# A change to a kernel

A Trainium2 kernel in raw Bass. Each change is traced through the code before it is run; then its result is given, and at the end why.

## The inputs

From the reference program:

~~~python
D_MODEL = 1024
BATCH = 1
SEQ = 1024
DEPTH = 1
D_MIX = D_MODEL
C_CONV = D_MIX // 4
C_POOL = D_MIX // 4
C_ATTN = D_MIX - C_CONV - C_POOL
DIFF_HEADS = 4
DIFF_HEAD_DIM = C_ATTN // (2 * DIFF_HEADS)
CONV_WIDTH = 31
POOL_WINDOWS = (2, 4, 8, 16)
POOL_GROUP = C_POOL // len(POOL_WINDOWS)
N_IN = 2 * C_CONV + C_POOL + 3 * C_ATTN
N_EXPERT_GROUPS = 4
EXPERTS_PER_GROUP = 4
N_EXPERTS = N_EXPERT_GROUPS * EXPERTS_PER_GROUP
D_EXPERT = D_MODEL // 4
MOE_TOP_K = 2
ATTN_BLOCK = 128
NORM_EPS = 1e-6
DEPTH_2 = 2
PLE_DIM = 256
EPS = 1e-6
MLA_HEADS = 4
MLA_Q_RANK = 384
MLA_KV_RANK = 256
MLA_NOPE = 128
MLA_ROPE = 64
MLA_V = 128
MLA_WIDTH = MLA_HEADS * MLA_V
ROPE_THETA = 10000.0
Q_BLOCK = 128
GLA_HEADS = 4
GLA_DK = 64
GLA_DV = 128
GLA_WIDTH = GLA_HEADS * GLA_DV
GLA_GATE_RANK = 16
GLA_TAU = 16.0
GLA_CHUNK = 64
D_MIX_2 = MLA_WIDTH + GLA_WIDTH
D_IN = sum(IN_SPLITS)
_drawn_inputs = setup_inputs
def setup_inputs(seed=0):
    out = dict(first_inputs(seed))
    for name, value in second_inputs(seed + 1).items():
        if name != "x":
            out[name + "_2"] = value
    return out
def setup_inputs(seed=0):
    import zlib
    import numpy as np
    out = dict(_drawn_inputs(seed))
    spreads = {}
    factors = {'conv_b': 3.333,
     'conv_ln_g': 4.686,
     'conv_ln_b': 5.549,
     'conv_pw_b': 3.004,
     'pool_scale': 4.021,
     'q_norm_g': 4.034,
     'k_norm_g': 3.552,
     'attn_sub_norm_g': 2.822,
     'router_g_b': 7.978,
     'router_e_b': 8.0,
     'ln_mix_2': 3.304,
     'mla_q_norm_2': 8.0,
     'mla_kv_norm_2': 8.0,
     'gla_b_gate_fwd_2': 4.463,
     'gla_b_gate_bwd_2': 4.271,
     'gla_out_norm_2': 6.697,
     'ple_norm_2': 8.0,
     'final_norm_2': 2.791}
    for name, (base, spread) in spreads.items():
        noise = np.random.default_rng([zlib.crc32(name.encode()), seed]).standard_normal(out[name].shape)
        drawn = base * np.exp(spread * noise) if base else spread * noise
        out[name] = __import__('jax').numpy.asarray(drawn.astype(out[name].dtype))
    for name, factor in factors.items():
        out[name] = (out[name] * factor).astype(out[name].dtype)
    return out
~~~

## The kernel

This version passes the check below. Parts that the changes do not touch are left out, as marked.

~~~python
from contextlib import ExitStack
import numpy as np
import concourse.bass as bass
from concourse import mybir
F32 = mybir.dt.float32
F32R = mybir.dt.float32r
I32 = mybir.dt.int32
U32 = mybir.dt.uint32
ALU = mybir.AluOpType
ACT = mybir.ActivationFunctionType
AX = mybir.AxisListType
ds = bass.ds
P = 128
S = 1024
D = 1024
NT = S // P
KD = D // P
HALF = 512
EPS = 1e-6
TAPS = 31
# ... lines 21 to 25 left out
PADP = 16
# ... lines 27 to 37 left out
V_AG, V_FG, V_CB, V_LG, V_LB, V_PB, V_PS, V_QG, V_KG, V_SG, V_FR, V_CW = 0, 8, 16, 18, 20, 22, 24, 26, 27, 28, 29, 37
NV1 = V_CW + 2 * TAPS
L_MIX, L_PLE, L_QN, L_KVN, L_GB, L_GO = 0, 8, 16, 19, 21, 25
# ... lines 41 to 60 left out
    def link(self, ins):
        self.n += 1
        ins.then_inc(self.semaphore, 1)
        self.eng.wait_ge(self.semaphore, self.base + self.n)
def settle(eng, semaphore):
    eng.sem_inc(semaphore, 1)
def accumulate(pe, o, pairs):
    last = len(pairs) - 1
    for i, (l, r) in enumerate(pairs):
        mm = pe.matmul(o, l, r, start=(i == 0), stop=(i == last))
    return mm
def accumulate_split(pe, o, parts, before=None):
    last = len(parts) - 1
    for i, (lh, ll, rh, rl) in enumerate(parts):
# ... lines 75 to 78 left out
        mm = pe.matmul(o, ll, rh, start=False, stop=(i == last))
    return mm
def program(nc, A, out):
    ctx = ExitStack()
    with ctx:
# ... lines 84 to 90 left out
        H = sb("H", [P, NT, D])
        HT = sb("HT", [P, KD, S])
        MIX = sb("MIX", [P, KD, S])
# ... lines 94 to 96 left out
        xn = sb("xn", [P, 2, D])
# ... lines 98 to 128 left out
        ident = sb("ident", [P, P])
        ones = sb("ones", [P, P])
        vec1 = sb("vec1", [P, NV1])
# ... lines 132 to 134 left out
        eps = sb("eps", [P, 1])
# ... lines 136 to 139 left out
        rope_w = sb("rope", [P, S + PADP])
# ... lines 141 to 147 left out
        pwb = small[:, 256:512].rearrange("p (c n) -> p c n", c=2)
# ... lines 149 to 151 left out
        def bank(b, n=HALF, at=0):
            return ps[:, b, at:at + n]
# ... lines 154 to 161 left out
        MXf = MIX[:, :, :].rearrange("p k t -> p (k t)")
# ... lines 163 to 165 left out
            return flat[:, i * S:(i + n) * S]
        u_pad = Hf[:, 0:2108].rearrange("p (c t) -> p c t", c=2)
        y_cv = Hf[:, 2108:4156].rearrange("p (c t) -> p c t", c=2)
        sq_cv = Hf[:, 0:2048].rearrange("p (c t) -> p c t", c=2)
        sig_g = Hf[:, 2108:4156].rearrange("p (c t) -> p c t", c=2)
        p_pad = Hf[:, 4156:6236].rearrange("p (c t) -> p c t", c=2)
# ... lines 172 to 178 stand in the diff
        qn = X[:, 9216:10240].rearrange("p (b n) -> p b n", b=2)
        V1 = WFf.rearrange("p (t n) -> p t n", t=NT)
        sS = [[slot(HTf, i) for i in range(3)], [slot(HTf, i) for i in (3, 4)]]
        ATb = slot(HTf, 5, 2).rearrange("p (b k q) -> p b k q", b=2, k=8)
# ... lines 183 to 188 stand in the diff
        TURNS = [sum(b // 4 + 1 for _, b in BLOCKS[:g]) for g in range(NB + 1)]
        qsum = stat[:, 0:16].rearrange("p (b g) -> p b g", b=2)
        qrs = stat[:, 16:32].rearrange("p (b g) -> p b g", b=2)
        lam4 = stat[:, 32:40]
        sm = sb("sm", [P, 4, 16])
        cpw = xn[:, 0, 512:1024].rearrange("p (k n) -> p k n", k=2)
# ... lines 195 to 233 left out
        wd = MXf[:, 0:4096].rearrange("p (b k n) -> p b k n", b=2, k=2)
# ... lines 235 to 237 left out
        in_row = slot(MXf, 6, 2).rearrange("p (c n) -> p c n", c=16)
# ... lines 239 to 241 left out
        hg = MXf[:, 4096:6144].rearrange("p (b n) -> p b n", b=2)
        hg_step = MXf[:, 4096:6144].rearrange("p (b n k) -> p b k n", b=2, k=KD)
# ... lines 244 to 253 left out
        hgT = MXf[:, 6144:8192].rearrange("p (b k n) -> p b k n", b=2, k=KD)
# ... lines 255 to 262 left out
        ks, Asum, Af, Ab = (MIX[:, i, :] for i in range(4))
# ... lines 264 to 273 left out
        sq_kv = [xn[:, 1, :], slot(X, 8)]
# ... lines 275 to 280 left out
        p_tok = [a.rearrange("p (t c) -> p t c", t=NT) for a in (slot(X, 3, 2), slot(MXf, 0, 2))]
        wpp = [a.rearrange("p (c n) -> p c n", c=2) for a in (slot(X, 5, 2), slot(MXf, 2, 2))]
# ... lines 283 to 290 left out
        kr0 = xn[64:P, 1, :]
# ... lines 292 to 318 left out
        pool_chain, dve_chain, act_chain = sem("pool_chain"), sem("dve_chain"), sem("act_chain")
        b_w, b_ready, b_evac = sems("b_w", 3), sem("b_ready"), sems("b_evac", 2)
# ... lines 321 to 323 left out
        cv_dve, pool_d = sem("cv_dve"), sem("pool_d")
        pl_ready, pl_evac = sem("pl_ready"), sem("pl_evac")
        ln_pe, ln_dve, ln_act = sem("ln_pe"), sem("ln_dve"), sem("ln_act")
        pw_ready, pw_evac = sem("pw_ready"), sem("pw_evac")
        lam_e, padded = sem("lam_e"), sem("padded")
        pw_in = sem("pw_in")
        s_ready, s_max, m_gl, e_ready, a_ready, t_ready, at_evac, o_ready, o_cp, o_n, ot_ready, ot_evac = (
# ... lines 331 to 380 left out
        def nt_act(act, N, t, ready, stored=None, squares=None, scale=True):
            if t < NT:
# ... lines 383 to 387 left out
                act.activation(xn[:, t % 2, :] if squares is None else squares, H[:, t, :], ACT.Square, accum_out=ss[:, t:t + 1]).then_inc(n_ss, 1)
            if t >= 1 and scale:
# ... lines 390 to 393 left out
                act.activation(xn[:, (t - 1) % 2, :], H[:, t - 1, :], ACT.Copy, scale=rs[:, t - 1:t]).then_inc(n_xn, 1)
# ... lines 395 to 416 left out
        def part_hi(act, to, of):
            act.activation(to, of, ACT.Copy).then_inc(wh_ready, 1)
# ... lines 419 to 436 left out
        def ht_hi(act, t):
            act.wait_ge(n_ht, ht_ready(0, t + 1))
            ts = slice(t * P, (t + 1) * P)
            act.activation(HTr[:, :, ts], MIX[:, :, ts], ACT.Copy).then_inc(mx_hi, 1)
        def ht_lo(dve, t):
            dve.wait_ge(mx_hi, t + 1)
            ts = slice(t * P, (t + 1) * P)
            dve.tensor_tensor(MIXr[:, :, ts], MIX[:, :, ts], HTr[:, :, ts].bitcast(F32), ALU.subtract).then_inc(mx_lo, 1)
# ... lines 445 to 456 left out
        def mix1_hi(act, t):
            ts = slice(t * P, (t + 1) * P)
            act.activation(HTr[:, :, ts], MIX[:, :, ts], ACT.Copy).then_inc(mx_hi, 1)
        def mix1_lo(dve, t):
            dve.wait_ge(mx_hi, NT + t + 1)
            ts = slice(t * P, (t + 1) * P)
            dve.tensor_tensor(MIXr[:, :, ts], MIX[:, :, ts], HTr[:, :, ts].bitcast(F32), ALU.subtract).then_inc(mx_lo, 1)
# ... lines 464 to 480 left out
        def proj_piece(pe, r, i):
# ... lines 482 to 486 left out
            accumulate(pe, bank(proj_banks[r] + i % 2), [(pT[r][:, c, t * P:(t + 1) * P], wpp[r][:, c, n * HALF:(n + 1) * HALF]) for c in range(2)]).then_inc(pg_ready, 1)
        def proj_evac(act, r, i):
            t, n = i // 2, i % 2
            act.wait_ge(pg_ready, r * 2 * NT + i + 1)
            act.activation(proj[r][:, t, n * HALF:(n + 1) * HALF], bank(proj_banks[r] + i % 2), ACT.Copy).then_inc(pg_sg, 1)
# ... lines 492 to 521 left out
        def _(sp):
# ... lines 523 to 530 left out
            for u in range(6):
                c, kind = u // 3, u % 3
                if u == 3:
                    with nc.allow_non_contiguous_dma(reason="gains and biases, one value a partition"):
# ... lines 535 to 546 left out
                        sp.wait_ge(padded, 1)
                        for g in range(4):
                            r = slice(64 * (g % 2), 64 * (g % 2) + 64)
                            sp.dma_start(pwb[r, g // 2, r], A["pool_w"][0, g]).then_inc(pw_in, 16)
# ... lines 551 to 556 left out
            for b in range(3):
# ... lines 558 to 561 left out
                if b == 1:
                    sp.wait_ge(b_ready, 2)
                    sp.dma_start(cpw, A["conv_pw_w"][0].rearrange("(k p) n -> p k n", p=P)).then_inc(pw_in, 16)
# ... lines 565 to 567 left out
            sp.wait_ge(pw_ready, 4)
            sp.wait_ge(pl_ready, 4)
            for t in range(NT):
                sp.dma_start(H[:, t, :], A["x"][0, t * P:(t + 1) * P, :]).then_inc(x_in[t], 16)
            sp.wait_ge(o_ready, HEADS * NT)
# ... lines 573 to 587 left out
            with sp.Fori(0, NT // 2) as i:
                for p in range(2):
                    sp.wait_ge(n_xn, i * 2 + (NT + p + 1))
                    sp.dma_start(xn_dram[ds((i * 2 + p) * P, P), :], xn[:, p, :]).then_inc(xn_st[p], 16)
# ... lines 592 to 698 left out
        def _(pool):
# ... lines 700 to 703 left out
            pool.memset(ones[:, :], 1.0).then_inc(idready, 1)
            pool.memset(mhalf[:, :], -0.5)
            pool.memset(eps[:, :], EPS).then_inc(idready, 1)
            pool.memset(vec2[:, LAYERS, :], 0.0)
            pool.memset(pwb[:, :, :], 0.0).then_inc(padded, 1)
# ... lines 709 to 720 left out
            for c in range(2):
# ... lines 722 to 729 left out
                for lo, ww in ((0, wA), (64, wB)):
# ... lines 731 to 735 left out
                    last = pool.tensor_tensor(pp[r, 2 * PADP:W0], ww[r, 2 * PADP:W0], pp[r, 2 * PADP:W0], ALU.subtract)
                    chain.link(last)
            pool.sem_inc(pool_d, 1)
            for q in range(NB):
                o, ssq, rsq = on[:, q % 3, :], sm[:, q % 4, 8:9], sm[:, q % 4, 9:10]
                pool.wait_ge(o_cp, q + 1)
# ... lines 742 to 752 left out
            pool.wait_ge(o_ready, HEADS * NT)
# ... lines 754 to 804 left out
            def layer(L):
# ... lines 806 to 820 left out
                pool.memset(MIX[:, 2:4, :], 0.0).then_inc(z_ready, 1)
# ... lines 822 to 862 left out
        def _(act):
            with nc.allow_non_contiguous_dma(reason="a gain, one value a partition"):
                act.dma_start(vec1[:, V_AG:V_AG + 8], A["attn_norm_g"][0].rearrange("(c p) -> p c", p=P)).then_inc(ag_in, 16)
            for t in range(NT):
                nt_act(act, 0, t, lambda t: (x_in[t], 16), squares=psf[:, 6 * HALF:8 * HALF], scale=False)
# ... lines 868 to 882 left out
            act.wait_ge(padded, 3)
            for c in range(2):
                for half in range(2):
                    n = 6 * c + half
                    act.wait_ge(b_ready, n + 1)
                    act.activation(sig_g[:, c, half * HALF:(half + 1) * HALF], bank(n % 2), ACT.Sigmoid).then_inc(b_evac[n % 2], 1)
# ... lines 889 to 892 left out
                for half in range(2):
                    n = 6 * c + 4 + half
                    act.wait_ge(b_ready, n + 1)
                    act.activation(p_pad[:, c, PADP + half * HALF:PADP + (half + 1) * HALF], bank(n % 2), ACT.Copy).then_inc(b_evac[n % 2], 1)
# ... lines 897 to 900 left out
            act.activation(lam4[:, 2:4], lam4[:, 0:2], ACT.Exp).then_inc(lam_e, 1)
            for n in range(3 * NT):
                act.wait_ge(c_ready, n + 1)
                if n < 2 * NT:
# ... lines 905 to 907 left out
                    act.activation(qtok[:, n % 2, :], bank(n % 2), ACT.Copy)
                    act.activation(xn[:, n % 2, 0:HALF], bank(n % 2), ACT.Square).then_inc(c_evac, 1)
                else:
                    act.activation(V1[:, n - 2 * NT, :], bank(n % 2), ACT.Copy).then_inc(c_evac, 1)
                if n < NT:
                    c_hi(act, 1, n)
# ... lines 914 to 943 stand in the diff
                    for j in range(b // 4 + 1):
                        act.wait_ge(t_ready, TURNS[q] + j + 1)
                        if q >= 2:
                            act.wait_ge(o_ready, q - 1)
                        k = min(4, b + 1 - 4 * j)
                        act.activation(ATb[:, q % 2, 4 * j:4 * j + k, :], quads(4 + j)[:, 0:k, :], ACT.Copy).then_inc(at_evac, 1)
                if g < NB:
                    W = (BLOCKS[g][1] + 1) * P
                    for m in range(2):
                        act.wait_ge(s_max, 2 * g + m + 1)
                        w = sS[m][g % (3 - m)][:, 0:W]
                        act.activation(w, w, ACT.Exp, scale=-1.0, bias=sm[:, g % 4, m:m + 1], accum_out=sm[:, g % 4, 4 + m:5 + m]).then_inc(e_ready, 1)
                if g >= 3:
                    q = g - 3
                    act.wait_ge(o_ready, q + 1)
                    if q >= 3:
                        act.wait_ge(ot_ready, q - 2)
                    act.activation(on[:, q % 3, :], bank(6, P, (q % 4) * P), ACT.Copy, scale=sm[:, q % 4, 6:7])
                    if q >= 1:
                        act.wait_ge(o_cp, q)
                    act.activation(osq, bank(6, P, (q % 4) * P), ACT.Square, scale=sm[:, q % 4, 6:7], accum_out=sm[:, q % 4, 8:9]).then_inc(o_cp, 1)
                if NB - NT <= g < NB:
                    o_hi(act, 0, g - (NB - NT))
            act.wait_ge(ot_evac, NB)
            for t in range(3):
                mix1_hi(act, t)
            for t in range(NT):
                if t + 3 < NT:
                    mix1_hi(act, t + 3)
# ... lines 973 to 975 left out
            for half in range(2):
                act.wait_ge(rt_ready, half + 1)
                act.activation(lgT[:, half * HALF:(half + 1) * HALF], bank(half), ACT.Copy).then_inc(rt_cp, 1)
            proj_turn_evac(act, 1, 0)
            act.wait_ge(rx, 1)
            act.activation(ge, ge, ACT.Exp).then_inc(rx, 1)
            proj_turn_evac(act, 1, 1)
            act.wait_ge(rx, 3)
            act.activation(le, le, ACT.Exp).then_inc(rx, 1)
# ... lines 985 to 988 left out
            def gate_up_hi(i, o):
                p = o % 2
                act.wait_ge(m_wgu[p], i * 32 + (32 * (o // 2) + 32))
                for g in range(2):
                    act.activation(wgu_hi[:, g, :, :], wgu[:, p, g, K0:KD, :], ACT.Copy).then_inc(m_gh, 1)
            def rows_hi_of(i, o):
                act.wait_ge(m_ht, i * 2 + (o + 1))
                act.activation(hgT_hi[:, :, :], hgT[:, o % 2, K0:KD, :], ACT.Copy).then_inc(m_xh, 1)
            def down_hi(i, o):
                p = o % 2
                act.wait_ge(m_wd[p], i * 16 + (16 * (o // 2) + 16))
                for k in range(2):
                    act.activation(wd_hi[:, k, :], wd[:, p, k, :], ACT.Copy).then_inc(m_dh, 1)
            def expert_act(i, o):
                t = i * 2 + o
                if has(i, o - 1):
                    act.wait_ge(m_at, t)
                    wait_past(act, m_dn, i * 2 + (o - 1))
                    act.activation(act_hi[:, :, :], quads(4)[:, 0:2, :], ACT.Copy).then_inc(m_aT, 1)
# ... lines 1008 to 1014 left out
                if has(i, o - 1):
# ... lines 1016 to 1018 left out
                    act.activation(yb[:, p, :], psf[:, 6 * HALF:8 * HALF], ACT.Copy).then_inc(m_y, 1)
# ... lines 1020 to 1030 left out
            def rows_hi(act, L, t):
                act.wait_ge(n_ht, ht_ready(L * 2 + 2, t + 1))
                ts = slice(t * P, (t + 1) * P)
                act.activation(HTr[:, :, ts], MIX[:, :, ts], ACT.Copy).then_inc(mx_hi, 1)
# ... lines 1035 to 1038 left out
            def layer(L):
                hc = Chain(act, act_chain, L * PER)
                def unit_hi(u):
                    w, n = 1 - u % 2, UNITS[u][3]
                    act.wait_ge(u_w[u % 2], L * 16 * W_LAYER[u % 2] + 16 * W_SOFAR[u])
                    act.activation(wu_hi[:, w, :, 0:n], WF[:, w, :, 0:n], ACT.Copy).then_inc(uh_ready, 1)
# ... lines 1045 to 1051 left out
                def evac(kind, i, between=None):
                    u = UI[(kind, i)]
                    for half in range(2):
                        hs = slice(half * HALF, (half + 1) * HALF)
                        act.wait_ge(u_ready, L * 2 * NU + 2 * u + half + 1)
                        if kind == "kl":
                            for to, at, m in ((0, 0, 64), (64, 32, 32), (96, 0, 32)):
                                act.activation(krr[to:to + m, hs], ps[at:at + m, half, :], ACT.Copy)
                            act.wait_ge(lz_ready, L * 2 + 1)
                            act.activation(lr_rows[64:P, hs], ps[64:P, half, :], ACT.Copy).then_inc(lr_hi, 1)
                        if kind in ("gq", "gk"):
                            if i == 1:
                                act.wait_ge(*gla(L, "q", 1))
                            dup, scale = (q_dup, 64 ** -0.5) if kind == "gq" else (k_dup, 1.0)
                            for h in range(2):
                                for r in range(2):
                                    o = act.activation(dup[h][64 * r:64 * r + 64, hs], ps[64 * h:64 * h + 64, half, :], ACT.Copy, scale=scale)
                        if kind == "gv":
                            o = act.activation(gv[i % 2][:, hs], bank(half), ACT.Copy)
                        if kind == "gg":
                            o = act.activation(MIX[:, 4 + i, hs], bank(half), ACT.Silu)
                        if kind == "ga":
                            o = act.activation(MIX[:, i, hs], bank(half), ACT.Silu)
                        if kind in ("cq", "ckv"):
# ... lines 1076 to 1079 left out
                            if (kind, i) == ("ckv", 1):
                                act.wait_ge(*gla(L, "done", 3))
                            to, sq = (c_q, sq_q) if kind == "cq" else (c_kv, sq_kv)
# ... lines 1083 to 1090 left out
                    if kind == "gv":
                        for half in range(2):
                            act.wait_ge(v_tp, L * 8 + (2 * i + half + 1))
                            act.activation(gv[i % 2][:, half * HALF:(half + 1) * HALF], bank(half), ACT.Copy).then_inc(v_ev, 1)
                def gate(h):
# ... lines 1096 to 1098 left out
                    for half in range(2):
                        hs, bias = slice(half * HALF, (half + 1) * HALF), vl[:, L_GB + h:L_GB + h + 1]
# ... lines 1101 to 1104 left out
                    act.activation(gt, gt, ACT.Ln, bias=ones[:, 0:1]).then_inc(g_act, 1)
                def exps(h):
# ... lines 1107 to 1110 left out
                    act.activation(gt, gt, ACT.Exp, scale=-1 / 16.0).then_inc(g_act, 1)
                    act.wait_ge(*gla(L, "d", h))
                    act.activation(la, la, ACT.Exp, scale=1 / 16.0).then_inc(g_act, 1)
# ... lines 1114 to 1116 left out
                    act.activation(decay, lasts, ACT.Exp, scale=1 / 16.0).then_inc(g_act, 1)
# ... lines 1118 to 1124 left out
                def square(h):
                    act.wait_ge(*gla(L, "o", h))
                    if h >= 1:
                        act.wait_ge(*gla(L, "done", h - 1))
# ... lines 1129 to 1131 left out
                def inv_rms(to, b, width, done):
# ... lines 1133 to 1135 left out
                    act.activation(to, to, ACT.Exp, scale=-0.5).then_inc(done, 1)
# ... lines 1137 to 1158 left out
                def latent_hi(i):
                    act.wait_ge(l_c, L * 2 + 1)
                    act.activation(cq_hi[:, i, :], c_q[i], ACT.Copy).then_inc(cqh_ready, 1)
                def up_hi(h):
                    act.wait_ge(uw[h % 2], L * 128 + 64 * (h // 2) + 64)
                    act.activation(uq_hi[h % 2][:, :, :], uq[h % 2], ACT.Copy).then_inc(uqh_ready, 1)
# ... lines 1165 to 1170 left out
                act.activation(kr_hi, kr, ACT.Copy).then_inc(z_ready, 1)
                assert hc.n == PER, hc.n
                def fill(f):
# ... lines 1174 to 1178 left out
                    act.activation(to, bank(f % 2), ACT.Copy).then_inc(fh_ready, 1)
                def weights_hi(i, k):
# ... lines 1181 to 1183 left out
                    act.activation(w_hi[n][:, k, :], WT[:, n, k, :], ACT.Copy).then_inc(wh_ready, 1)
                def mix_hi(t):
                    ts = slice(t * P, (t + 1) * P)
                    act.activation(HTr[:, :, ts], MIX[:, :, ts], ACT.Copy).then_inc(mx_hi, 1)
# ... lines 1188 to 1193 left out
                for g in range(STEPS):
                    if g < 4 * NT:
# ... lines 1196 to 1198 left out
                        act.activation(xn[:, g % 2, :], psf[:, (2 + 2 * (g % 2)) * HALF:(4 + 2 * (g % 2)) * HALF], ACT.Exp, scale=MLA_SCALE,
                                       bias=sm[:, g % 2, 1:2], accum_out=sm[:, g % 2, 2:3]).then_inc(a_e, 1)
# ... lines 1201 to 1205 left out
                    if 1 <= g <= 4 * NT:
# ... lines 1207 to 1210 left out
                        for i in range(2):
                            act.wait_ge(a_t[i], L * 4 * NT + q + 1)
                            act.activation(PTr[G % 2][:, 0, 4 * i:4 * i + 4, (q % 2) * P:(q % 2 + 1) * P], quads(6 + i), ACT.Copy).then_inc(pt_hi, 1)
# ... lines 1214 to 1256 left out
        def _(pe):
# ... lines 1258 to 1272 left out
            for u in range(6):
                pe.wait_ge(wl_ready, u + 1)
                for half in range(2):
                    n, hs = 2 * u + half, slice(half * HALF, (half + 1) * HALF)
                    if n >= 2:
                        pe.wait_ge(b_evac[n % 2], n // 2)
# ... lines 1279 to 1282 left out
            pe.wait_ge(b_evac[0], 6)
            pe.wait_ge(b_evac[1], 6)
            def turn(n):
# ... lines 1286 to 1288 left out
                for h in range(4):
                    tp = pe.transpose(bank(2 + n % 2, P, h * P), qn[:, n % 2, h * P:(h + 1) * P], ident[:, :])
                tp.then_inc(c_tp, 1)
            for n in range(3 * NT):
                blk, t = n // NT, n % NT
                ts = slice(t * P, (t + 1) * P)
                if t == 0 and blk < 2:
                    pe.wait_ge(wl_ready, 6 + (blk + 1) * KD)
                if n >= 2:
                    pe.wait_ge(c_evac, n - 1)
                accumulate_split(pe, bank(n % 2), [(HTr[:, k, ts], MIXr[:, k, ts], wc_hi[blk][:, k, :], WTr[:, blk % 2, k, :]) for k in range(KD)],
# ... lines 1300 to 1337 stand in the diff
                    pe.wait_ge(a_ready, q + 1)
                    if q >= 1:
                        pe.wait_ge(at_evac, TURNS[q])
                    for j in range(b // 4 + 1):
                        for k in range(4 * j, min(4 * j + 4, b + 1)):
                            tp = pe.transpose(bank(4 + j, P, (k % 4) * P), sS[0][q % 3][:, k * P:(k + 1) * P], ident[:, :])
                        tp.then_inc(t_ready, 1)
                if 3 <= g < NB + 3:
                    q = g - 3
                    h, b = BLOCKS[q]
                    pe.wait_ge(at_evac, TURNS[q + 1])
                    if q >= 1:
                        pe.wait_ge(o_cp, q)
                    accumulate(pe, bank(6, P, (q % 4) * P), [(ATb[:, q % 2, k, :], V1[:, k, h * P:(h + 1) * P]) for k in range(b + 1)]).then_inc(o_ready, 1)
                if g >= 5:
                    q = g - 5
                    pe.wait_ge(o_n, q + 1)
                    if q >= 1:
                        pe.wait_ge(ot_evac, q)
                    pe.transpose(bank(7, P, (q % 4) * P), on[:, q % 3, :], ident[:, :]).then_inc(ot_ready, 1)
            pe.wait_ge(ot_evac, NB)
            for n in range(2):
                pe.wait_ge(wl_ready, W_O + (n + 1) * KD)
                for t in range(NT):
                    u, ts = n * NT + t, slice(t * P, (t + 1) * P)
                    if u >= 2:
                        pe.wait_ge(wo_evac, u - 1)
                    if n == 0:
# ... lines 1366 to 1372 left out
            for half in range(2):
# ... lines 1374 to 1376 left out
                accumulate(pe, bank(half), [(WF[:, 0, k, :], HT[:, k, half * HALF:(half + 1) * HALF]) for k in range(KD)]).then_inc(rt_ready, 1)
            pe.wait_ge(rt_cp, 2)
            for t in range(NT):
                tp = pe.transpose(bank(2 + t // 4, P, (t % 4) * P), lgT[:, t * P:(t + 1) * P], ident[:, :])
# ... lines 1381 to 1388 left out
            pe.matmul(bank(7, 16), ones[:, :], upto[:, :, NT - 1:NT].rearrange("p e t -> p (e t)"), start=True, stop=True)
            pe.matmul(place, tri, MM.rearrange("p e t -> p t e"), start=True, stop=False)
            pe.matmul(place, ones[:, :], below.rearrange("p e t -> p t e"), start=False, stop=True).then_inc(rp_ready, 1)
# ... lines 1392 to 1401 left out
            def turn_rows(i, o):
# ... lines 1403 to 1405 left out
                for c in range(KD):
                    tp = pe.transpose(bank(c // 4, P, (c % 4) * P), hg_step[:, p, c, :], ident[:, :])
# ... lines 1408 to 1425 left out
            def turn_act(i, o):
                pe.wait_ge(m_act, i * 2 + (o + 1))
                pe.wait_ge(*m_at_tile(m_al, i, o - 1))
                for k in range(2):
                    tp = pe.transpose(bank(4, P, k * P), act_step[:, o % 2, k, :], ident[:, :])
# ... lines 1431 to 1455 left out
            def layer(L):
# ... lines 1457 to 1494 left out
                def inner(h):
# ... lines 1496 to 1505 left out
                    if h >= 1:
                        pe.wait_ge(*gla(L, "done", h - 1))
# ... lines 1508 to 1528 left out
                def squares(h):
                    pe.wait_ge(*gla(L, "sq", h))
# ... lines 1531 to 1557 left out
                pe.wait_ge(*gla(L, "done", 3))
# ... lines 1559 to 1602 left out
                for g in range(STEPS):
# ... lines 1604 to 1627 left out
                    if 1 <= g <= 4 * NT:
                        q = g - 1
                        pe.wait_ge(a_p, L * 4 * NT + q + 1)
                        for half in range(2):
                            if q >= 1:
                                pe.wait_ge(a_tev[half], L * 4 * NT + q)
                            for k in range(4):
                                tp = pe.transpose(bank(6 + half, P, k * P), xn[:, q % 2, (4 * half + k) * P:(4 * half + k + 1) * P], ident[:, :])
# ... lines 1636 to 1668 left out
        def _(dve):
# ... lines 1670 to 1672 left out
            for t in range(NT + 1):
                if t < NT:
                    dve.wait_ge(n_rs, t + 1)
                    dve.wait_ge(n_tp, t + 1)
                    dve.tensor_scalar(xn[:, t % 2, :], H[:, t, :], rs[:, t:t + 1], None, ALU.mult).then_inc(n_xn, 1)
                if t >= 1:
                    nt_dve(dve, 0, t - 1, vec1[:, V_AG:V_AG + 8], MIX)
# ... lines 1680 to 1688 left out
            dve.memset(p_pad[:, :, 0:PADP], 0.0).then_inc(padded, 1)
            dve.memset(u_pad[:, :, 0:PADC], 0.0).then_inc(padded, 1)
            dve.wait_ge(const_in, 16 * 19)
            chain.link(dve.tensor_scalar(vec1[:, V_QG:V_QG + 1], vec1[:, V_QG:V_QG + 1], -DH ** -0.5, None, ALU.mult))
            chain.link(dve.tensor_scalar(vec1[:, V_SG:V_SG + 1], vec1[:, V_SG:V_SG + 1], 1.0 - LAM_INIT, None, ALU.mult))
            for i in range(2):
# ... lines 1695 to 1700 stand in the diff
                    dve.wait_ge(b_ready, n + 1)
                    dve.wait_ge(b_evac[n % 2], 3 * c + 1)
# ... lines 1703 to 1729 stand in the diff
                    if n >= 2:
                        dve.wait_ge(c_rs, n - 1)
                    dve.tensor_reduce(qsum[:, n % 2, :], xn[:, n % 2, 0:HALF].rearrange("p (g d) -> p g d", d=DH), AX.X, ALU.add).then_inc(c_red, 1)
                    if n < NT:
                        c_lo(dve, 1, n)
                    if n == 2 * NT - 1:
# ... lines 1736 to 1742 stand in the diff
                    if q >= 2:
                        dve.wait_ge(c_tp, q - 1)
                    dve.tensor_tensor(qn[:, q % 2, :].rearrange("p (g d) -> p g d", d=DH), qtok[:, q % 2, :].rearrange("p (g d) -> p g d", d=DH),
                                      qrs[:, q % 2, :].unsqueeze(2).to_broadcast([P, 8, DH]), ALU.mult).then_inc(c_qn, 1)
                if n >= 2:
                    q = n - 2
# ... lines 1749 to 1755 stand in the diff
                dve.wait_ge(ln_pe, half + 1)
                for c in range(2):
                    xc = dve.scalar_tensor_tensor(out=y_cv[:, c, hs], in0=bank(4 + half), scalar=-1.0 / 256, in1=y_cv[:, c, hs], op0=ALU.mult, op1=ALU.add)
# ... lines 1759 to 1766 stand in the diff
            dve.wait_ge(c_ready, 3 * NT)
            dve.wait_ge(idready, 4)
            for g in range(NB + 5):
                if g < NB and g % NT == 0:
                    h = BLOCKS[g][0]
                    if g >= 1:
                        dve.wait_ge(s_max, 2 * g)
                    chain.link(dve.tensor_scalar(BH, shared[:, 0:S], kc[:, K_SLOPE + h:K_SLOPE + h + 1], None, ALU.mult))
                if g < NB:
                    b = BLOCKS[g][1]
                    W = (b + 1) * P
                    for m in range(2):
# ... lines 1779 to 1783 left out
                        dve.tensor_tensor_reduce(sS[m][g % (3 - m)][:, 0:W], psf[:, 2 * m * HALF:2 * m * HALF + W], BH[:, S - P - b * P:S],
                                                 1.0, -NEG, ALU.add, ALU.min, sm[:, g % 4, m:m + 1]).then_inc(s_max, 1)
                if 1 <= g <= NB:
                    q = g - 1
                    W = (BLOCKS[q][1] + 1) * P
                    t = sm[:, q % 4, :]
                    dve.wait_ge(e_ready, 2 * q + 2)
                    chain.link(dve.reciprocal(t[:, 6:8], t[:, 4:6]))
# ... lines 1792 to 1794 left out
                if g >= 5:
                    q = g - 5
                    h, b = BLOCKS[q]
                    dve.wait_ge(ot_ready, q + 1)
                    dve.tensor_scalar(MIX[:, 4 + h, b * P:(b + 1) * P], bank(7, P, (q % 4) * P), vec1[:, V_SG:V_SG + 1], None, ALU.mult).then_inc(ot_evac, 1)
# ... lines 1800 to 1803 left out
            for u in range(2 * NT):
# ... lines 1805 to 1813 left out
                if u >= NT + 2:
                    nt_dve(dve, 1, t - 2, vec1[:, V_FG:V_FG + 8])
            for t in (NT - 2, NT - 1):
                nt_dve(dve, 1, t, vec1[:, V_FG:V_FG + 8])
# ... lines 1818 to 1837 left out
            chain.link(dve.reciprocal(g_p, g_sum))
# ... lines 1839 to 1852 left out
            chain.link(dve.reciprocal(den, den))
# ... lines 1854 to 1972 left out
            def layer(L):
# ... lines 1974 to 1977 left out
                def rows_lo(t):
# ... lines 1979 to 1982 left out
                    dve.tensor_tensor(Hr[:, t, :, :], MIX[:, :, ts], HTr[:, :, ts].bitcast(F32), ALU.subtract).then_inc(mx_lo, 1)
# ... lines 1984 to 2046 left out
                def finish(h):
# ... lines 2048 to 2054 left out
                    dve.scalar_tensor_tensor(out=MIX[:, 4 + h, :], in0=sqg, scalar=vl[:, L_GO:L_GO + 1], in1=MIX[:, 4 + h, :], op0=ALU.mult, op1=ALU.mult).then_inc(g_dve, 1)
# ... lines 2056 to 2106 left out
                def mix_lo(j, t):
                    dve.wait_ge(mx_hi, mx_at(L, 1 + j, t))
                    ts = slice(t * P, (t + 1) * P)
                    dve.tensor_tensor(MIXr[:, :, ts], MIX[:, :, ts], HTr[:, :, ts].bitcast(F32), ALU.subtract).then_inc(mx_lo, 1)
# ... lines 2111 to 2115 left out
                for g in range(STEPS):
                    if 1 <= g <= 4 * NT:
# ... lines 2118 to 2120 left out
                        dve.tensor_scalar(xn[:, q % 2, :], xn[:, q % 2, :], sm[:, q % 2, 3:4], None, ALU.mult).then_inc(a_p, 1)
                    if g < 4 * NT:
                        dve.wait_ge(a_s, L * 4 * NT + g + 1)
                        hc.link(dve.tensor_reduce(sm[:, g % 2, 0:1], psf[:, (2 + 2 * (g % 2)) * HALF:(4 + 2 * (g % 2)) * HALF], AX.X, ALU.max))
                        dve.tensor_scalar(sm[:, g % 2, 1:2], sm[:, g % 2, 0:1], -MLA_SCALE, None, ALU.mult).then_inc(a_neg, 1)
# ... lines 2126 to 2204 left out
~~~

## The check

Each version is built for the chip and then run in the instruction-level simulator with its race detector on. The run must end, and the outputs must be finite and agree with the reference within bounds. A version can fail by a data race, a semaphore race, a deadlock, NaN or inf, wrong values, a read of memory that it has not written, or a refusal by the build. The simulator fills memory that was never written with NaN and refuses most reads of bytes that still belong to an earlier tile.

## Change 1, to the kernel above

~~~diff
--- before.py
+++ after.py
@@ -172,7 +172,7 @@
         wA = Hf[:, 6236:7276]
         fix16 = Hf[:, 7276:7292]
         wB = rope_w[:, 0:S + PADP]
-        r_cv = MXf[:, 0:1024]
+        r_cv = xn[:, 1, :]
         qT = X[:, 0:4096].rearrange("p (h t) -> p h t", h=4)
         kT = X[:, 4096:8192].rearrange("p (h t) -> p h t", h=4)
         qtok = X[:, 8192:9216].rearrange("p (b n) -> p b n", b=2)
@@ -183,6 +183,8 @@
         BH = slot(HTf, 7)
         on = xn[:, 0, 0:384].rearrange("p (b q) -> p b q", b=3)
         osq = xn[:, 0, 384:512]
+        LN_SUMS, LN_SQUARES, POOLED, POINTWISE = 2 * NT + 4, 2 * NT + 6, (3, 5), (9, 11)
+        EARLY = (6, 12, 18, 20)
         ORDER = [b for i in range(NT // 2) for b in (NT - 1 - i, i)]
         BLOCKS = [(h, b) for h in range(HEADS) for b in ORDER]
         NB = len(BLOCKS)
@@ -914,30 +916,38 @@
                 if n == 2 * NT - 1:
                     for k in range(KD):
                         c_hi(act, 2, k)
-            for c in range(2):
-                for half in range(2):
-                    n = 2 * c + half
-                    act.wait_ge(pl_ready, n + 1)
-                    act.activation(MIX[:, 2 + c, half * HALF:(half + 1) * HALF], bank(n), ACT.Copy, scale=vec1[:, V_PS + c:V_PS + c + 1]).then_inc(pl_evac, 1)
-            for half in range(2):
-                act.wait_ge(ln_dve, half + 1)
-                for c in range(2):
-                    sq = act.activation(sq_cv[:, c, half * HALF:(half + 1) * HALF], y_cv[:, c, half * HALF:(half + 1) * HALF], ACT.Square)
-                sq.then_inc(ln_act, 1)
-            for half in range(2):
-                act.wait_ge(ln_pe, half + 3)
-                act.activation(r_cv[:, half * HALF:(half + 1) * HALF], bank(6 + half), ACT.Sqrt, scale=1.0 / 256, bias=eps[:, 0:1]).then_inc(ln_act, 1)
+                if n == LN_SUMS + 1:
+                    for half in range(2):
+                        act.wait_ge(ln_dve, half + 1)
+                        for c in range(2):
+                            sq = act.activation(sq_cv[:, c, half * HALF:(half + 1) * HALF], y_cv[:, c, half * HALF:(half + 1) * HALF], ACT.Square)
+                        sq.then_inc(ln_act, 1)
+                if n == LN_SQUARES + 1:
+                    for half in range(2):
+                        act.wait_ge(ln_pe, half + 3)
+                        act.activation(r_cv[:, half * HALF:(half + 1) * HALF], bank(6 + half), ACT.Ln, scale=1.0 / 256, bias=eps[:, 0:1]).then_inc(ln_act, 1)
+                    act.wait_ge(ln_act, 4)
+                    act.activation(r_cv, r_cv, ACT.Exp, scale=-0.5).then_inc(ln_act, 1)
             for half in range(2):
                 act.wait_ge(ln_dve, half + 3)
                 for c in range(2):
                     yy = y_cv[:, c, half * HALF:(half + 1) * HALF]
                     si = act.activation(yy, yy, ACT.Silu, scale=vec1[:, V_LG + c:V_LG + c + 1], bias=vec1[:, V_LB + c:V_LB + c + 1])
                 si.then_inc(ln_act, 1)
-            for n in range(4):
-                half, m = n // 2, n % 2
-                act.wait_ge(pw_ready, n + 1)
-                act.activation(MIX[:, m, half * HALF:(half + 1) * HALF], bank(n), ACT.Identity, bias=vec1[:, V_PB + m:V_PB + m + 1]).then_inc(pw_evac, 1)
+            def pooled(i):
+                c, half = i // 2, i % 2
+                act.wait_ge(pl_ready, i + 1)
+                act.activation(MIX[:, 2 + c, half * HALF:(half + 1) * HALF], bank(1 + 2 * half), ACT.Copy, scale=vec1[:, V_PS + c:V_PS + c + 1]).then_inc(pl_evac, 1)
+            def pointwise(i):
+                half, m = i // 2, i % 2
+                act.wait_ge(pw_ready, i + 1)
+                act.activation(MIX[:, m, half * HALF:(half + 1) * HALF], bank(1 + 2 * m), ACT.Identity, bias=vec1[:, V_PB + m:V_PB + m + 1]).then_inc(pw_evac, 1)
             for g in range(NB + 3):
+                for i in (0, 1):
+                    if g in POOLED:
+                        pooled(2 * POOLED.index(g) + i)
+                    if g in POINTWISE:
+                        pointwise(2 * POINTWISE.index(g) + i)
                 if 2 <= g < NB + 2:
                     q = g - 2
                     b = BLOCKS[q][1]
@@ -1300,38 +1310,47 @@
                                  (lambda k: pe.wait_ge(wl_ready, 6 + 2 * KD + k + 1)) if n == 2 * NT else None).then_inc(c_ready, 1)
                 if 2 <= n < 2 * NT + 2:
                     turn(n - 2)
+                if n == LN_SUMS:
+                    pe.wait_ge(cv_dve, 1)
+                    for half in range(2):
+                        accumulate(pe, bank(4 + half), [(ones[:, :], y_cv[:, c, half * HALF:(half + 1) * HALF]) for c in range(2)]).then_inc(ln_pe, 1)
+                if n == LN_SQUARES:
+                    for half in range(2):
+                        pe.wait_ge(ln_act, half + 1)
+                        accumulate(pe, bank(6 + half), [(ones[:, :], sq_cv[:, c, half * HALF:(half + 1) * HALF]) for c in range(2)]).then_inc(ln_pe, 1)
             pe.wait_ge(c_evac, 3 * NT)
             pe.wait_ge(c_tev, 2 * NT)
-            pe.wait_ge(pool_d, 1)
-            pe.wait_ge(pw_in, 80)
-            for c in range(2):
-                for half in range(2):
-                    pe.matmul(bank(2 * c + half), pwb[:, c, :], p_pad[:, c, PADP + half * HALF:PADP + (half + 1) * HALF], start=True, stop=True).then_inc(pl_ready, 1)
-            pe.wait_ge(cv_dve, 1)
-            for half in range(2):
-                accumulate(pe, bank(4 + half), [(ones[:, :], y_cv[:, c, half * HALF:(half + 1) * HALF]) for c in range(2)]).then_inc(ln_pe, 1)
-            for half in range(2):
-                pe.wait_ge(ln_act, half + 1)
-                accumulate(pe, bank(6 + half), [(ones[:, :], sq_cv[:, c, half * HALF:(half + 1) * HALF]) for c in range(2)]).then_inc(ln_pe, 1)
-            pe.wait_ge(pl_evac, 4)
-            pe.wait_ge(pw_in, 80)
-            for n in range(4):
-                half, m = n // 2, n % 2
-                pe.wait_ge(ln_act, half + 5)
-                accumulate(pe, bank(n), [(cpw[:, c, m * P:(m + 1) * P], y_cv[:, c, half * HALF:(half + 1) * HALF]) for c in range(2)]).then_inc(pw_ready, 1)
-            pe.wait_ge(pw_evac, 4)
+            def pooled(i):
+                c, half = i // 2, i % 2
+                if i == 0:
+                    pe.wait_ge(pool_d, 1)
+                    pe.wait_ge(pw_in, 80)
+                pe.matmul(bank(1 + 2 * half), pwb[:, c, :], p_pad[:, c, PADP + half * HALF:PADP + (half + 1) * HALF], start=True, stop=True).then_inc(pl_ready, 1)
+            def pointwise(i):
+                half, m = i // 2, i % 2
+                pe.wait_ge(ln_act, half + 6)
+                accumulate(pe, bank(1 + 2 * m), [(cpw[:, c, m * P:(m + 1) * P], y_cv[:, c, half * HALF:(half + 1) * HALF]) for c in range(2)]).then_inc(pw_ready, 1)
             for g in range(NB + 5):
                 if g < NB:
                     h, b = BLOCKS[g]
                     W = (b + 1) * P
                     if g >= 1:
                         pe.wait_ge(s_max, 2 * g)
+                    if g - 1 in POOLED:
+                        pe.wait_ge(pl_evac, 2 * POOLED.index(g - 1) + 2)
+                    if g - 1 in POINTWISE:
+                        pe.wait_ge(pw_evac, 2 * POINTWISE.index(g - 1) + 2)
                     for j in range((W + HALF - 1) // HALF):
                         w = min(HALF, W - j * HALF)
                         for m in range(2):
                             r = slice(64 * m, 64 * m + 64)
                             mm = pe.matmul(bank(2 * m + j, w), qT[r, h, b * P:(b + 1) * P], kT[r, h, j * HALF:j * HALF + w], start=True, stop=True)
                     mm.then_inc(s_ready, 1)
+                    for i in (0, 1):
+                        if g in POOLED:
+                            pooled(2 * POOLED.index(g) + i)
+                        if g in POINTWISE:
+                            pointwise(2 * POINTWISE.index(g) + i)
                 if 2 <= g < NB + 2:
                     q = g - 2
                     b = BLOCKS[q][1]
@@ -1695,6 +1714,22 @@
                 chain.link(dve.tensor_tensor(lamt[:, 2 * i, :], lamt[:, 2 * i, :], lamt[:, 2 * i + 1, :], ALU.mult))
                 chain.link(dve.tensor_reduce(lam4[:, i:i + 1], lamt[:, 2 * i, :], AX.X, ALU.add))
             dve.sem_inc(lam_e, 1)
+            PASSES = [(c, j) for c in range(2) for j in range(TAPS)]
+            done = 0
+            def convolve(last):
+                nonlocal done
+                while done < min(last, len(PASSES)):
+                    c, j = PASSES[done]
+                    w = vec1[:, V_CW + TAPS * c + j:V_CW + TAPS * c + j + 1]
+                    uu = u_pad[:, c, j:j + S]
+                    if j == 0:
+                        for half in range(2):
+                            dve.wait_ge(b_evac[half], 3 * c + 2)
+                        o = dve.tensor_scalar(y_cv[:, c, :], uu, w, vec1[:, V_CB + c:V_CB + c + 1], ALU.mult, ALU.add)
+                    else:
+                        o = dve.scalar_tensor_tensor(out=y_cv[:, c, :], in0=uu, scalar=w, in1=y_cv[:, c, :], op0=ALU.mult, op1=ALU.add)
+                    chain.link(o)
+                    done += 1
             for c in range(2):
                 for half in range(2):
                     n = 6 * c + 2 + half
@@ -1703,27 +1738,16 @@
                     dve.tensor_tensor(u_pad[:, c, PADC + half * HALF:PADC + (half + 1) * HALF], bank(n % 2),
                                       sig_g[:, c, half * HALF:(half + 1) * HALF], ALU.mult).then_inc(b_evac[n % 2], 1)
                 if c == 0:
+                    dve.wait_ge(padded, 3)
                     for u in range(3, 6):
                         b_lo(dve, u)
+                        convolve(EARLY[u - 3])
+            convolve(EARLY[3])
             for k in range(KD):
                 c_lo(dve, 0, k)
             dve.wait_ge(lam_e, 2)
             chain.link(dve.tensor_tensor(lam4[:, 4:5], lam4[:, 2:3], lam4[:, 3:4], ALU.subtract))
             chain.link(dve.tensor_scalar(lam4[:, 4:5], lam4[:, 4:5], LAM_INIT, -1.0, ALU.add, ALU.mult))
-            dve.wait_ge(padded, 3)
-            tap = 0
-            def convolve(last):
-                nonlocal tap
-                while tap < min(last, TAPS):
-                    for c in range(2):
-                        w = vec1[:, V_CW + TAPS * c + tap:V_CW + TAPS * c + tap + 1]
-                        uu = u_pad[:, c, tap:tap + S]
-                        if tap == 0:
-                            o = dve.tensor_scalar(y_cv[:, c, :], uu, w, vec1[:, V_CB + c:V_CB + c + 1], ALU.mult, ALU.add)
-                        else:
-                            o = dve.scalar_tensor_tensor(out=y_cv[:, c, :], in0=uu, scalar=w, in1=y_cv[:, c, :], op0=ALU.mult, op1=ALU.add)
-                    chain.link(o)
-                    tap += 1
             for n in range(2 * NT + 2):
                 if n < 2 * NT:
                     dve.wait_ge(c_evac, n + 1)
@@ -1736,7 +1760,7 @@
                         for k in range(KD):
                             c_lo(dve, 2, k)
                     else:
-                        convolve(5 * (n + 1) // 4)
+                        convolve(EARLY[3] + 2 * (n + 1))
                 if 1 <= n <= 2 * NT:
                     q = n - 1
                     dve.wait_ge(c_rs, q + 1)
@@ -1749,7 +1773,7 @@
                     dve.wait_ge(c_tp, q + 1)
                     to, gc = (qT, V_QG) if q < NT else (kT, V_KG)
                     dve.tensor_scalar(to[:, :, (q % NT) * P:(q % NT + 1) * P], quads(2 + q % 2), vec1[:, gc:gc + 1], None, ALU.mult).then_inc(c_tev, 1)
-            convolve(TAPS)
+            convolve(len(PASSES))
             dve.drain().then_inc(cv_dve, 1)
             for half in range(2):
                 hs = slice(half * HALF, (half + 1) * HALF)
@@ -1759,8 +1783,7 @@
                 xc.then_inc(ln_dve, 1)
             for half in range(2):
                 hs = slice(half * HALF, (half + 1) * HALF)
-                dve.wait_ge(ln_act, half + 3)
-                chain.link(dve.reciprocal(r_cv[:, hs], r_cv[:, hs]))
+                dve.wait_ge(ln_act, 5)
                 for c in range(2):
                     yn = dve.tensor_tensor(y_cv[:, c, hs], y_cv[:, c, hs], r_cv[:, hs], ALU.mult)
                 yn.then_inc(ln_dve, 1)
~~~

### Trace

1. Hunks in order.
 - `r_cv` moves from `MXf[:, 0:1024]` to `xn[:, 1, :]`.
 - New constants: LN_SUMS=20, LN_SQUARES=22, POOLED=(3,5), POINTWISE=(9,11), EARLY=(6,12,18,20).
 - ScalarE: layer-norm squares go to n=21 and the inverse root to n=23 of the QKV loop, with Sqrt replaced by Ln then Exp. Pooled and pointwise evacuations go into the attention loop, banks 1 and 3.
 - TensorE: LN sums (banks 4, 5) at n=20, squares (6, 7) at n=22; pooled and pointwise matmuls in attention.
 - VectorE: `convolve` goes channel by channel and starts in the b stage; the `padded` wait moves up; `reciprocal` is removed; the wait becomes `ln_act` 5.

2. New home of `r_cv`. Who else holds `xn[:, 1, :]`? ScalarE writes `xn[:, n % 2, 0:HALF]` for n<16, last odd n=15, read by VectorE's `tensor_reduce`. The write of `r_cv` at n=23 waits `ln_pe` 3. That follows `ln_act`, which follows `ln_dve`, which VectorE raises only after its whole n loop. `cpw`, `on` and `osq` all lie in `xn[:, 0]`. The old home is MIX[:, 0], part of the lo data that QKV reads through n=23; the new one is not.

3. Early convolution against `sig_g`. Both names cover `Hf[:, 2108:4156]`. Does pass 0 overwrite a sigmoid not yet used? Counts on `b_evac[half]` for channel c: sigmoid 3c+1, VectorE product 3c+2, pool copy 3c+3. Pass (0,0) waits for 2 on both halves, so both products that read `sig_g[:, 0]` are complete. ScalarE's channel-1 sigmoid writes columns 3132:4156, which are `y_cv[:, 1]`. The b stage reaches only pass 18, then 20, all of c=0 (31 passes). Pass 31, the first of c=1, runs at n=5 (limit 20+12=32) and waits for 5, the channel-1 products. No overlap remains.

4. Padding and taps. `u_pad[:, c, j:j + S]` needs the pads: `dve.wait_ge(padded, 3)` now precedes the first pass. The gains come under `const_in` 304, waited earlier on the same engine. Each pass is linked, so the read-modify-write of `y_cv` waits for the preceding one; the Trainium skill warns that VectorE order alone does not make such a read safe. Limits by hand: n=0 gives 22, n=14 gives 50, then `convolve(len(PASSES))` gives 62. All taps are applied once. The final `drain` raises `cv_dve`. More links are made on `chain`; its use after line 1854 is not printed.

5. Can the QKV loop lock? TensorE at n=20 waits `cv_dve` 1. VectorE needs `c_evac` up to 16 and `c_tp` up to 16, the latter from `turn(15)` at n=17. Both precede n=20. ScalarE at n=21 has evacuated its item and waits `ln_dve`, which needs `ln_pe` 1 and 2, already issued at n=20. TensorE at n=21 needs `c_evac` 20; at n=22 it needs 21 and then `ln_act` 1 and 2, raised by ScalarE at n=21 after evacuation 22. ScalarE at n=23 waits `ln_pe` 3 and 4, issued at n=22; TensorE at n=23 needs only `c_evac` 22. The chain is acyclic.

6. Semaphore values of `ln_act`: squares 1, 2; Ln 3, 4; Exp 5; Silu 6, 7. ScalarE waits 4 before the in-place Exp, covering the Ln results. VectorE waits 5, TensorE waits 6 and 7. One engine makes all increments. Value: exp(-0.5·ln(v/256+eps)) is the inverse root that Sqrt and reciprocal gave, and the argument is positive through `eps`.

7. Removed waits: does `eps` or `ones` lose its order from the dropped `pool_d`? ScalarE has `act.wait_ge(padded, 3)`, and one of those increments is on the memset of `pwb`, after `eps` and `ones` on GpSimd. VectorE waits it too, before `cv_dve`. `sq_cv` covers `u_pad`, whose last reader is before `cv_dve`. Covered.

8. PSUM in attention. ORDER is 7,0,6,1,5,2,4,3, so g=3, 5, 9, 11 have b=1, 2, 0, 1 and W at most 384: only banks 0 and 2 are scored. Banks 1 and 3 were last read by VectorE for g-1, and TensorE waits `s_max` 2g before this step. ScalarE reads 1 and 3 while VectorE reads 0 and 2, different banks, so the collision that the Trainium skill describes on its PSUM page does not arise. At g=4 TensorE waits `pl_evac` 2, at g=6 4, at g=10 `pw_evac` 2, at g=12 4.
 Banks 4 to 7: VectorE's reads of 4 and 5 end before its attention loop, so before `a_ready`; ScalarE's reads of 6 and 7 precede `at_evac`.

9. Indices: pooled i=2, c=1, half=0 uses bank 1 on both engines and MIX[:, 3, 0:512]. Pointwise i=3, half=1, m=1 uses bank 3 on both, MIX[:, 1, 512:1024]. TensorE's half+6 matches step 6. `pw_in` 80 is waited once at i=0 and covers `cpw`, which stays outside the 0:512 that `on` and `osq` take.

10. Attention deadlock: ScalarE at g=3 waits `pl_ready` 1, 2. TensorE reaches them after `s_max` 6, which needs the scores of g=2, and after ScalarE's g=2 copies; nothing needs ScalarE at g=3. At g=9 TensorE needs ScalarE through g=8 only. `pool_d` comes before GpSimd's attention loop. The chain is open-ended.

11. H reload: sync waits `pw_ready` 4 and `pl_ready` 4, now reached at g=11, after every read of `y_cv` and `p_pad`. ScalarE's later read of MIX follows `ot_evac` NB, which through TensorE's g=12 wait includes `pw_evac` 4. Ordered.

12. Weighing. No fault found. The riskiest access is `y_cv` over `sig_g` in the early convolution, closed by `dve.wait_ge(b_evac[half], 3 * c + 2)`; next are banks 1 and 3 in attention, closed by the `pl_evac` and `pw_evac` waits. Unprinted users of `xn[:, 1]` and of the chain leave a small doubt. The forecast is that the version passes.

Verdict before the run: it passes the check (chance of passing: 88 in 100).

### Result

The version passed the check. It also gave the right result on a Trainium2 chip.

## Why change 1 passed

A near version failed with a data race:

~~~text
RaceCondition: Single-core race (core 0)
READ(H) without proper synchronization with prior op WRITE(H) which is DVE instruction #45, but this READ is only synchronized with DVE instructions through #44.
Prior Instruction I-12063 : DVE TensorTensor wait:S[b_evac1]>=1 out=[dt.float32@H_set+542:[[8192, 128], [1, 512]]] in=[dt.float32@ps_set+512:[[4096, 128], [1, 512]], dt.float32@H_set+2620:[[8192, 128], [1, 512]]] op=AluOpType.mult  update:S[b_evac1]++1
[cut]
~~~

From that version to this one (the hunks that bear on the fault; 9 others are left out):

~~~diff
--- before.py
+++ after.py
@@ -1725,4 +1724,6 @@
                     uu = u_pad[:, c, j:j + S]
                     if j == 0:
+                        for half in range(2):
+                            dve.wait_ge(b_evac[half], 3 * c + 2)
                         o = dve.tensor_scalar(y_cv[:, c, :], uu, w, vec1[:, V_CB + c:V_CB + c + 1], ALU.mult, ALU.add)
                     else:
~~~

The easiest place to break is the first tap of a channel. The change starts `convolve` inside the b stage, just after the products are written to `u_pad` on the same engine. `convolve` reads `u_pad[:, c, j:j + S]`, so pass (0, 0) reads H columns 0 to 1023 a partition.

The near version's message names the write: a DVE TensorTensor waiting `S[b_evac1]>=1`, out at H 542 for 512 columns, inputs PSUM and H 2620. That is the channel-0, half-1 product, `sig_g` at 2108+512 and `u_pad` at 542. It covers 542 to 1053, so it overlaps. The message as cut does not name the reader; in the printed code only the convolution taps read these columns of `u_pad`, and the added lines stand directly before the first tap. The read was ordered with DVE only through #44, the product being #45.

The differing lines are `for half in range(2):` and `dve.wait_ge(b_evac[half], 3 * c + 2)`. Each bank's count is sigmoid 3c+1, product 3c+2, so both halves are complete at 2 for c=0 and 5 for c=1. The deciding rule is the message's: issue order on one engine does not order a read after a write. The Trainium skill's VectorE page agrees, though it measured that one intervening op removes the stale read, and `b_lo` stands between here. How the near version behaves on the chip is not run.

The trace in hindsight. The forecast was right. Step 3 decided it by counting the product as 3c+2, but it asked only about the overwrite of `sig_g`; the near version's race is on `u_pad`. Step 4 checked the pads and the `y_cv` links, not the product-to-tap read.

Step 10 is false in "and after ScalarE's g=2 copies": TensorE at g=3 issues `pooled` before `pe.wait_ge(at_evac, TURNS[q])`, so those copies are not awaited first.

Step 8 leans on the left-out producer of `a_ready`. The pass settles for the checker the doubts of step 12 about other users of `xn[:, 1]` and of the chain.

To carry over. When a vector computation is moved up beside its producer on the same engine, check that a semaphore wait or an explicit drain, not queue order, covers each input's last write, as well as any buffer its output overlays.
